# A change to a kernel

A Trainium2 kernel in Tile. Each change is traced through the code before it is run; then its result is given, and at the end why.

## The reference

~~~python
import jax, jax.numpy as jnp
from jax import lax
import numpy as np
D_MODEL = 1024
BATCH = 1
SEQ = 1024
DEPTH = 1
PLE_DIM = 256
EPS = 1e-6
GMLP_WIDTH = 1024
GMLP_GROUPS = 4
GMLP_GROUP_DIM = GMLP_WIDTH // GMLP_GROUPS
GMLP_CHUNK = 128
HGRN_HEADS = 8
HGRN_KEY_DIM = 128
HGRN_VAL_DIM = 128
HGRN_FORGET_WIDTH = HGRN_HEADS * HGRN_KEY_DIM
HGRN_WIDTH = HGRN_HEADS * HGRN_VAL_DIM
HGRN_CHUNK = 32
COL_SIZES = (GMLP_WIDTH, GMLP_WIDTH, GMLP_WIDTH, HGRN_FORGET_WIDTH, HGRN_FORGET_WIDTH, HGRN_WIDTH, HGRN_WIDTH, D_MODEL, D_MODEL)
IN_COLS = sum(COL_SIZES)
SPLIT_POINTS = tuple(int(c) for c in np.cumsum(COL_SIZES)[:-1])
kernel_name = "hybrid_gmlp_hgrn2_gated_block"
def rms_norm(x, g):
    xf = x.astype(jnp.float32)
    y = xf * lax.rsqrt(jnp.mean(xf * xf, axis=-1, keepdims=True) + EPS)
    return (y * g.astype(jnp.float32)).astype(x.dtype)
def layer_norm(x, g, b):
    xf = x.astype(jnp.float32)
    mu = jnp.mean(xf, axis=-1, keepdims=True)
    xc = xf - mu
    y = xc * lax.rsqrt(jnp.mean(xc * xc, axis=-1, keepdims=True) + EPS)
    return (y * g.astype(jnp.float32) + b.astype(jnp.float32)).astype(x.dtype)
def gmlp_spatial_gating(u, v, ln_g, ln_b, w_s, b_s):
    bsz, t, _ = u.shape
    n = t // GMLP_CHUNK
    v = layer_norm(v, ln_g, ln_b)
    v = v.reshape(bsz, n, GMLP_CHUNK, GMLP_GROUPS, GMLP_GROUP_DIM)
    causal = jnp.tril(jnp.ones((GMLP_CHUNK, GMLP_CHUNK), dtype=bool))
    w = jnp.where(causal[None], w_s, jnp.zeros_like(w_s))
    v = jnp.einsum('gts,bnsgc->bntgc', w, v) + b_s.T[:, :, None]
    return u * v.reshape(bsz, t, GMLP_WIDTH)
def hgrn2_chunked(q, k, g, v):
    bsz, t = q.shape[:2]
    n = t // HGRN_CHUNK
    def to_chunks(a):
        return a.reshape(bsz, n, HGRN_CHUNK, HGRN_HEADS, a.shape[-1]).transpose(1, 0, 3, 2, 4)
    qc, kc, gc, vc = to_chunks(q), to_chunks(k), to_chunks(g), to_chunks(v)
    causal = jnp.tril(jnp.ones((HGRN_CHUNK, HGRN_CHUNK), dtype=bool))[:, :, None]
    def step(state, inp):
        qb, kb, gb, vb = inp
        cum = jnp.cumsum(gb, axis=2)
        o_inter = jnp.einsum('bhtd,bhdv->bhtv', qb * jnp.exp(cum), state)
        diff = cum[:, :, :, None, :] - cum[:, :, None, :, :]
        decay = jnp.exp(jnp.where(causal, diff, -jnp.inf))
        scores = jnp.einsum('bhtd,bhsd,bhtsd->bhts', qb, kb, decay)
        o = o_inter + jnp.einsum('bhts,bhsv->bhtv', scores, vb)
        last = cum[:, :, -1:, :]
        state = jnp.exp(last[:, :, 0, :])[..., None] * state + jnp.einsum('bhsd,bhsv->bhdv', kb * jnp.exp(last - cum), vb)
        return state, o
    s0 = jnp.zeros((bsz, HGRN_HEADS, HGRN_KEY_DIM, HGRN_VAL_DIM), jnp.float32)
    _, o = lax.scan(step, s0, (qc, kc, gc, vc))
    return o.transpose(1, 0, 3, 2, 4).reshape(bsz, t, HGRN_HEADS, HGRN_VAL_DIM)
def setup_inputs(seed: int = 0) -> dict:
    key = jax.random.key(seed)
    ks = jax.random.split(key, 20)
    f32 = jnp.float32
    def nrm(k, shape, scale):
        return jax.random.normal(k, shape, f32) * scale
    return {
        "x": nrm(ks[0], (BATCH, SEQ, D_MODEL), 1.0),
        "p": nrm(ks[1], (DEPTH, BATCH, SEQ, PLE_DIM), 1.0),
        "w_in": nrm(ks[2], (DEPTH, D_MODEL, IN_COLS), D_MODEL ** -0.5),
        "gmlp_ln_g": 1.0 + nrm(ks[3], (DEPTH, GMLP_WIDTH), 0.05),
        "gmlp_ln_b": nrm(ks[4], (DEPTH, GMLP_WIDTH), 0.02),
        "gmlp_w_s": nrm(ks[5], (DEPTH, GMLP_GROUPS, GMLP_CHUNK, GMLP_CHUNK), 0.5 * GMLP_CHUNK ** -0.5),
        "gmlp_b_s": 1.0 + nrm(ks[6], (DEPTH, GMLP_GROUPS, GMLP_CHUNK), 0.05),
        "hgrn_lb_logits": nrm(ks[7], (DEPTH + 1, HGRN_FORGET_WIDTH), 0.5),
        "hgrn_norm_g": 1.0 + nrm(ks[8], (DEPTH, HGRN_HEADS, HGRN_VAL_DIM), 0.05),
        "w_branch_a": nrm(ks[9], (DEPTH, GMLP_WIDTH, D_MODEL), GMLP_WIDTH ** -0.5),
        "w_branch_b": nrm(ks[10], (DEPTH, HGRN_WIDTH, D_MODEL), HGRN_WIDTH ** -0.5),
        "w_out": nrm(ks[11], (DEPTH, D_MODEL, D_MODEL), D_MODEL ** -0.5),
        "g_pre": 1.0 + nrm(ks[12], (DEPTH, D_MODEL), 0.05),
        "g_post": 1.0 + nrm(ks[13], (DEPTH, D_MODEL), 0.05),
        "w_ple": nrm(ks[14], (DEPTH, PLE_DIM, D_MODEL), PLE_DIM ** -0.5),
        "w_ple_gate": nrm(ks[15], (DEPTH, D_MODEL, D_MODEL), D_MODEL ** -0.5),
        "b_ple_gate": nrm(ks[16], (DEPTH, D_MODEL), 0.02),
        "g_ple": 1.0 + nrm(ks[17], (DEPTH, D_MODEL), 0.05),
    }
def reference(x, p, w_in, gmlp_ln_g, gmlp_ln_b, gmlp_w_s, gmlp_b_s, hgrn_lb_logits, hgrn_norm_g,
              w_branch_a, w_branch_b, w_out, g_pre, g_post, w_ple, w_ple_gate, b_ple_gate, g_ple):
    bsz, t, _ = x.shape
    lower_bounds = jnp.cumsum(jax.nn.softmax(hgrn_lb_logits.astype(jnp.float32), axis=0), axis=0)
    for i in range(DEPTH):
        h = rms_norm(x, g_pre[i])
        proj = h @ w_in[i]
        u, v, z_a, q, f, inp, z_b, a_a, a_b = jnp.split(proj, SPLIT_POINTS, axis=-1)
        y_a = gmlp_spatial_gating(jax.nn.gelu(u, approximate=False), jax.nn.gelu(v, approximate=False),
                                  gmlp_ln_g[i], gmlp_ln_b[i], gmlp_w_s[i], gmlp_b_s[i])
        y_a = (y_a * jax.nn.silu(z_a)) @ w_branch_a[i]
        lb = lower_bounds[i]
        forget = lb + (1.0 - lb) * jax.nn.sigmoid(f.astype(jnp.float32))
        k_in = (1.0 - forget).reshape(bsz, t, HGRN_HEADS, HGRN_KEY_DIM)
        log_f = jnp.log(forget).reshape(bsz, t, HGRN_HEADS, HGRN_KEY_DIM)
        q_h = (jax.nn.silu(q.astype(jnp.float32)) * (HGRN_KEY_DIM ** -0.5)).reshape(bsz, t, HGRN_HEADS, HGRN_KEY_DIM)
        v_h = inp.astype(jnp.float32).reshape(bsz, t, HGRN_HEADS, HGRN_VAL_DIM)
        o = hgrn2_chunked(q_h, k_in, log_f, v_h)
        o = rms_norm(o, hgrn_norm_g[i]).reshape(bsz, t, HGRN_WIDTH).astype(x.dtype)
        y_b = (o * jax.nn.silu(z_b)) @ w_branch_b[i]
        merged = jax.nn.sigmoid(a_a) * y_a + jax.nn.sigmoid(a_b) * y_b
        x = x + rms_norm(merged @ w_out[i], g_post[i])
        e = p[i].astype(x.dtype) @ w_ple[i]
        gate = jax.nn.sigmoid(x @ w_ple_gate[i] + b_ple_gate[i])
        x = x + rms_norm(e * gate, g_ple[i])
    return x
_first_inputs = setup_inputs
def setup_inputs(seed=0):
    import zlib
    import numpy as np
    out = dict(_first_inputs(seed))
    spreads = {}
    factors = {}
    for name, (base, spread) in spreads.items():
        noise = np.random.default_rng([zlib.crc32(name.encode()), seed]).standard_normal(out[name].shape)
        drawn = base * np.exp(spread * noise) if base else spread * noise
        out[name] = __import__('jax').numpy.asarray(drawn.astype(out[name].dtype))
    for name, factor in factors.items():
        out[name] = (out[name] * factor).astype(out[name].dtype)
    return out
_narrow_inputs = setup_inputs
def setup_inputs(seed=0):
    out = dict(_narrow_inputs(seed))
    wider = {'gmlp_ln_g': 12.0, 'gmlp_ln_b': 12.0, 'gmlp_b_s': 3.9, 'b_ple_gate': 12.0}
    for name, times in wider.items():
        mean = out[name].mean()
        out[name] = (mean + times * (out[name] - mean)).astype(out[name].dtype)
    return out
_drawn_inputs = setup_inputs
def setup_inputs(seed=0):
    import zlib
    import numpy as np
    out = dict(_drawn_inputs(seed))
    spreads = {}
    factors = {}
    for name, (base, spread) in spreads.items():
        noise = np.random.default_rng([zlib.crc32(name.encode()), seed]).standard_normal(out[name].shape)
        drawn = base * np.exp(spread * noise) if base else spread * noise
        out[name] = __import__('jax').numpy.asarray(drawn.astype(out[name].dtype))
    for name, factor in factors.items():
        out[name] = (out[name] * factor).astype(out[name].dtype)
    return out
~~~

## The kernel

This version passes the check below. Parts that the changes do not touch are left out, as marked.

~~~python
from contextlib import ExitStack
import concourse.bass as bass
import concourse.tile as tile
from concourse import mybir
from concourse.masks import make_identity
from concourse._compat import with_exitstack
F32 = mybir.dt.float32
F32R = mybir.dt.float32r
I32 = mybir.dt.int32
U8 = mybir.dt.uint8
AF = mybir.ActivationFunctionType
ALU = mybir.AluOpType
AX = mybir.AxisListType
P = 128
T = 1024
D = 1024
NK = D // P
NT = T // P
NH = 8
# ... lines 20 to 27 stand in the diff
QSCALE = 128.0 ** -0.5
COL_U, COL_V, COL_ZA, COL_Q, COL_F, COL_I, COL_ZB, COL_AA, COL_AB = range(0, 9 * 1024, 1024)
@with_exitstack
def hybrid_block(
    ctx: ExitStack,
    tc: tile.TileContext,
# ... lines 34 to 37 left out
    gmlp_ln_b: bass.AP,
    gmlp_w_s: bass.AP,
    gmlp_b_s: bass.AP,
# ... lines 41 to 52 left out
):
# ... lines 54 to 56 left out
    w_ple, w_ple_gate, gmlp_w_s = w_ple[0], w_ple_gate[0], gmlp_w_s[0]
    def pool(name, **kw):
        stack = ExitStack()
        return stack, stack.enter_context(tc.tile_pool(name=name, **kw))
    base = ctx.enter_context(tc.tile_pool(name="base", bufs=1))
    dram = ctx.enter_context(tc.tile_pool(name="dram", bufs=1, space=bass.MemoryType.DRAM))
    psd = ctx.enter_context(tc.tile_pool(name="psd", bufs=4, space=bass.MemoryType.PSUM))
    pss = ctx.enter_context(tc.tile_pool(name="pss", bufs=4, space=bass.MemoryType.PSUM))
    wst, wp = pool("wp", bufs=2)
    b_sp = [dram.tile([P, T], F32, name=f"b_sp{j}") for j in range(8)]
    ga_sp = [dram.tile([P, T], F32, name=f"ga_sp{j}") for j in range(8)]
    bf_sp = [dram.tile([P, 2, T], F32, name=f"bf_sp{j}") for j in range(4)]
    v_sp = [dram.tile([P, 8, P], F32, name=f"v_sp{j}") for j in range(8)]
    f_sp = [dram.tile([P, T], F32, name=f"f_sp{j}") for j in range(8)]
# ... lines 71 to 77 stand in the diff
    wo_sp = {n: dram.tile([P, 4, 512], F32, name=f"wo_{n}") for n in ("t1", "t2", "t3", "t4")}
    e_sp = [dram.tile([P, 2, D], F32, name=f"e_sp{t}") for t in range(NT // 2)]
    gb_sp = [dram.tile([P, T], F32, name=f"gb_sp{j}") for j in range(8)]
    ident = base.tile([P, P], F32, name="ident")
    cst, cp = pool("consts", bufs=1)
    sst, sp = pool("setup", bufs=1)
# ... lines 84 to 91 left out
    def small():
        return pss.tile([P, 512], F32, tag="small", name="small")
    for _ in range(WARM):
        wps = small()
        nc.tensor.matmul(out=wps, lhsT=warm[:, 0:P], rhs=warm, start=True, stop=True)
    def transpose(o, i):
        n = i.shape[0]
        nc.tensor.transpose(out=o, in_=i, identity=ident[:n, :n])
    def rsqrt(pl, v, n, tag):
# ... lines 101 to 103 left out
        nc.vector.tensor_scalar(out=y.bitcast(I32), in0=v.bitcast(I32), scalar1=-0.5,
                                scalar2=float(0x5F3759DF), op0=ALU.mult, op1=ALU.add)
        nc.vector.tensor_scalar(out=vh, in0=v, scalar1=-0.5, scalar2=None, op0=ALU.mult)
        for _ in range(3):
# ... lines 108 to 112 left out
            nc.vector.scalar_tensor_tensor(out=y, in0=a, scalar=1.5, in1=y, op0=ALU.add, op1=ALU.mult)
        return y
    def rms_scale(pl, ssq, n, width, tag):
        v = pl.tile([P, n], F32, tag=f"{tag}m", name=f"{tag}m")
        nc.vector.tensor_scalar(out=v, in0=ssq, scalar1=1.0 / width, scalar2=EPS, op0=ALU.mult, op1=ALU.add)
        return rsqrt(pl, v, n, tag)
    def split(hi, lo, src):
        nc.scalar.copy(out=hi, in_=src)
        nc.vector.tensor_tensor(out=lo, in0=src, in1=hi.bitcast(F32), op=ALU.subtract)
    def split_dve(hi, lo, src):
        nc.vector.tensor_copy(out=hi, in_=src)
        nc.vector.tensor_tensor(out=lo, in0=src, in1=hi.bitcast(F32), op=ALU.subtract)
    def weight_load(src):
        raw = wp.tile([P, NK, P], F32, tag="raw", name="raw", bufs=RAWS)
        nc.sync.dma_start(out=raw, in_=src.rearrange("(k p) c -> p k c", p=P))
        return raw
    def unit(k):
        return [wp.tile([P, 512], F32R, tag=n, name=n, bufs=UNITS).rearrange("p (k c) -> p k c", k=k)
                for n in ("hi", "lo")]
    def weight_split(raw, splitter):
        parts = []
        for kh in range(2):
            parts.append(unit(4))
            splitter(*parts[-1], raw[:, 4 * kh:4 * kh + 4, :])
        return (lambda k: parts[k // 4][0][:, k % 4, :]), (lambda k: parts[k // 4][1][:, k % 4, :])
    def weights(src):
        return weight_split(weight_load(src), split)
    def accumulate(ps, w, act, parts):
# ... lines 141 to 159 left out
    def wide_load(w, kh, c0, pl=None, tag="raw"):
        raw = (pl or wp).tile([P, 4, 256], F32, tag=tag, name=tag, bufs=RAWS)
        nc.sync.dma_start(out=raw, in_=w[kh * 512:(kh + 1) * 512, c0:c0 + 256].rearrange("(k p) c -> p k c", p=P))
        return raw
    def units_of(a, splitter):
        parts = []
# ... lines 166 to 170 left out
        (ah, al), (hi, lo) = lhs, rhs
# ... lines 172 to 186 left out
    qg = cp.tile([P, NH], F32, name="qg")
# ... lines 188 to 190 left out
    ones = cp.tile([P, P], F32, name="ones")
    mask0 = cp.tile([P, 8, 16], U8, name="mask0")
    masks = {(H, d): cp.tile([P, 64 * (4 - d)], U8, name=f"mask{H}_{d}") for H in (2, 8) for d in (1, 2, 3)}
    dmask = cp.tile([P, 8, 32], U8, name="dmask")
# ... lines 195 to 197 left out
    for tp in range(4):
        nc.sync.dma_start(out=pins[:, 2 * tp:2 * tp + 2, :],
                          in_=p[tp * 256:(tp + 1) * 256, :].rearrange("(t p) c -> p t c", p=P))
        if tp % 3 == 0:
            s = slice(tp // 3 * 512, tp // 3 * 512 + 512)
            raw = wp.tile([P, 2, 512], F32, tag="raw", name="raw", bufs=RAWS)
            nc.sync.dma_start(out=raw, in_=w_ple[:, s].rearrange("(k p) c -> p k c", p=P))
            split(*(a[:, :, s] for a in wple), raw)
        pt = small()
# ... lines 207 to 229 left out
    for quarter in range(4):
# ... lines 231 to 235 left out
        if quarter < 2:
            raw = wide_load(w_in, quarter, COL_I)
        ssq = sp.tile([P, 2], F32, name=f"ssq{quarter}")
        for i, t in enumerate(ts):
            sq = sp.tile([P, D], F32, tag="sq", name="sq")
# ... lines 241 to 247 left out
        for kp in range(NK // 2):
            pt = small()
# ... lines 250 to 252 left out
            for i in range(2):
                k = 2 * kp + i
                hi, lo = (a(k, q0, 256) for a in hT)
                src = pt[:, i * 256:(i + 1) * 256]
# ... lines 257 to 261 left out
    rows = kp.tile([32, P], F32, name="rows")
# ... lines 263 to 302 left out
    for H in (2, 8):
# ... lines 304 to 314 left out
    def run(steps):
        for _ in steps:
            pass
# ... lines 318 to 336 left out
        nc.scalar.copy(out=r, in_=ps)
# ... lines 338 to 357 left out
    def token_pair(w0, c0, b, sink):
# ... lines 359 to 382 left out
        def result(i, half, banks, kept, own=False):
# ... lines 384 to 391 left out
        s1 = combine(a[0, 1], a[1, 1], ALU.add, room("S"))
        prod(last, a[1, 0], b["b21"])
        result(0, 0, last, p1)
        s2 = combine(s1, a[0, 0], ALU.subtract, room("S2"))
        prod(chain, s2, b["t2"], True)
        u2 = keep(chain)
        prod(b5, s1, b["t1"])
        s3 = combine(a[0, 0], a[0, 1], ALU.subtract, s1)
        prod(chain, s3, b["t3"], True)
        u3 = keep(chain)
        s4 = combine(a[1, 0], s2, ALU.subtract, s2)
        prod(b4, a[1, 1], b["t4"])
        result(1, 1, b5, u3, True)
        prod(b5, s4, b["b22"], True)
# ... lines 406 to 408 left out
    sust, su = pool("sums", bufs=1)
    def join_tile(tag="q", bufs=4):
        return su.tile([P, 512], F32, tag=tag, name=tag, bufs=bufs)
    t4 = []
    def join(b, k):
        o = join_tile()
        nc.vector.tensor_tensor(out=o, in0=b[0][:, k, :].bitcast(F32), in1=b[1][:, k, :].bitcast(F32), op=ALU.add)
        return o
    def sums(k):
        b12, t1 = join(blk[0, 1], k), join(blk[0, 0], k)
        nc.vector.tensor_tensor(out=t1, in0=b12, in1=t1, op=ALU.subtract)
        split(t_blk[0][0][:, k, :], t_blk[0][1][:, k, :], t1)
        t2 = join(blk[1, 1], k)
        nc.vector.tensor_tensor(out=b12, in0=t2, in1=b12, op=ALU.subtract)
        split(t_blk[2][0][:, k, :], t_blk[2][1][:, k, :], b12)
        nc.vector.tensor_tensor(out=t2, in0=t2, in1=t1, op=ALU.subtract)
        split(t_blk[1][0][:, k, :], t_blk[1][1][:, k, :], t2)
        t4.append(join_tile("t4", 4))
        b21 = join(blk[1, 0], k)
        nc.vector.tensor_tensor(out=t4[k], in0=b21, in1=t2, op=ALU.subtract)
# ... lines 429 to 434 left out
    t4_blk = slot(xp, "x01", [P, 4, 512], "t3")
    for k in range(4):
        split(t4_blk[0][:, k, :], t4_blk[1][:, k, :], t4[k])
    sust.close()
    h_blocks = {"b11": blk[0, 0], "b21": blk[1, 0], "b22": blk[1, 1], "t4": t4_blk,
                "t1": t_blk[0], "t2": t_blk[1], "t3": t_blk[2]}
    token_pair(COL_I, 512, h_blocks, to_heads)
    wst2, wk = pool("w_out_sums", bufs=1)
    for k in range(4):
# ... lines 444 to 449 left out
        for n, t in (("t1", t12[:, 0]), ("t2", t12[:, 1]), ("t3", t34[:, 0]), ("t4", t34[:, 1])):
            nc.gpsimd.dma_start(out=wo_sp[n][:, k, :], in_=t)
    def gelu_norm(c0, g, r):
        nc.scalar.activation(out=r, in_=r, func=AF.Gelu)
        to_norm(c0, g, r)
    token_pair(COL_V, 0, h_blocks, gelu_norm)
    wst2.close()
    kst, kp = pool("sp_setup", bufs=1)
# ... lines 458 to 464 stand in the diff
    nc.vector.tensor_copy(out=wT.rearrange("p g t -> p (g t)"), in_=pw)
    nc.gpsimd.affine_select(out=wT, in_=wT, pattern=[[0, 4], [1, P]], compare_op=ALU.is_ge,
                            fill=0.0, base=0, channel_multiplier=-1)
    nc.gpsimd.dma_start(out=wT_sp, in_=wT)
# ... lines 469 to 476 stand in the diff
    for half in range(2):
        pb = small()
        for i in range(4):
            j = 4 * half + i
            g = j // 2
            nc.tensor.matmul(out=pb[:, i * P:(i + 1) * P], lhsT=lnb[:, j * P:(j + 1) * P],
                             rhs=rs[:, g * P:(g + 1) * P], start=True, stop=False)
            nc.tensor.matmul(out=pb[:, i * P:(i + 1) * P], lhsT=ones[0:1, :],
                             rhs=bs[:, g * P:(g + 1) * P], start=False, stop=True)
# ... lines 486 to 490 left out
    var = tk.tile([P, 8], F32, name="var")
    for n in range(8):
        nc.vector.bn_aggr(out=mv[:, n, :], in_=stats[:, n, :, :])
    nc.vector.tensor_scalar(out=var, in0=mv[:, :, 1], scalar1=EPS, scalar2=None, op0=ALU.add)
    nc.vector.tensor_copy(out=rv, in_=rsqrt(tk, var, 8, "ln"))
# ... lines 496 to 521 stand in the diff
                     lambda a: a.rearrange("p (b two) -> p b two", two=2)[:, :, 1])
        nc.vector.tensor_tensor(out=pairs0, in0=even(K), in1=odd(Qp), op=ALU.mult)
        yield
        def pair_level(l, G):
            H = 1 << l
            nb = 64 // H
            n = T // (2 * H)
            qv = Qp.rearrange("p (b two h) -> p b two h", two=2, h=H)
            kv = K.rearrange("p (b two h) -> p b two h", two=2, h=H)
            gv = G.rearrange("p (b two) -> p b two", two=2)
            if l:
                pl = small()
                for c in range(8):
                    for b in range(nb):
# ... lines 536 to 557 stand in the diff
            gv = G.rearrange("p (b j) -> p b j", j=4)
            X = gp.tile([P, n, 6, H], F32, tag="X", name="X")
            W = gp.tile([P, n, 2], F32, tag="W", name="W")
            Gn = gp.tile([P, n], F32, tag=f"Gq{H}", name=f"Gq{H}")
            def g(j, w=1):
                return gv[:, :, j:j + w].broadcast_to([P, n, H]) if w == 1 else \
                    gv[:, :, j:j + w].unsqueeze(3).broadcast_to([P, n, w, H])
            nc.scalar.copy(out=X[:, :, 0:3, :], in_=qv[:, :, 1:4, :])
            nc.vector.tensor_tensor(out=X[:, :, 3:5, :], in0=qv[:, :, 2:4, :], in1=g(1, 2), op=ALU.mult)
            nc.vector.tensor_tensor(out=X[:, :, 5, :], in0=X[:, :, 4, :], in1=g(1), op=ALU.mult)
            yield
            w = 8 // H
            pl = small()[:, 0:384]
            for c in range(8):
                for b in range(4):
                    i = 4 * c + b
# ... lines 574 to 579 stand in the diff
            nc.vector.tensor_tensor(out=Gn, in0=gv[:, :, 0], in1=W[:, :, 0], op=ALU.mult)
            yield
            plv = pl.rearrange("p (b j h) -> p b j h", j=6, h=H)
            nv = near.rearrange("p c (b j h) -> p (c b) j h", j=4, h=H)
            for d, j0 in ((1, 0), (2, 3), (3, 5)):
                nc.vector.copy_predicated(
# ... lines 586 to 645 stand in the diff
            o = po[c // 4][:, (c % 4) * P:(c % 4 + 1) * P]
# ... lines 647 to 673 stand in the diff
        return w.rearrange("(k two p) c -> two p k c", two=2, p=P)
    def product(o, a, b, onto=False):
        wh, wl = unit(4)
        split(wh, wl, a)
        for k in range(4):
            for i, (w, x_) in enumerate(((wh, b[1]), (wh, b[0]), (wl, b[0]))):
# ... lines 680 to 684 left out
    def keep(src):
        o = quarter_tile()
        nc.scalar.copy(out=o, in_=src)
        return o
    def pair(a11, a21, a12, a22, b, post, out=None, mid=None):
        chain, b4, b5, last = (big() for _ in range(4))
        def sum_tile(tag):
            return pp.tile([P, 4, P], F32, tag=tag, name=tag, bufs=1)
        def result(i, half, x_, y, room):
            o = out(i, half) if out else room
            nc.vector.tensor_tensor(out=o, in0=x_, in1=y, op=ALU.add)
            post(i, half, o)
        product(chain, a11, b["b11"])
        p1 = keep(chain)
        yield
        s1 = combine(a21, a22, ALU.add, sum_tile("S"))
        product(b4, a22, b["t4"])
        yield
        if mid:
            mid()
        s2 = combine(s1, a11, ALU.subtract, sum_tile("S2"))
        product(chain, s2, b["t2"], True)
        u2 = keep(chain)
        yield
        product(b5, s1, b["t1"])
        yield
        s3 = combine(a11, a21, ALU.subtract, s1)
        product(chain, s3, b["t3"], True)
        u3 = keep(chain)
        yield
        s4 = combine(a12, s2, ALU.subtract, s2)
        product(last, a12, b["b21"])
        result(1, 1, b5, u3, quarter_tile())
        yield
        product(b5, s4, b["b22"], True)
# ... lines 720 to 722 left out
        yield
    def weight_pair(w, c0, b, post):
        yield from weight_product(pair_load(w, c0), b, post)
    def pair_load(w, c0):
        r = []
        for half in w:
            r.append(wp.tile([P, 4, 256], F32, tag="raw", name="raw", bufs=RAWS))
# ... lines 730 to 735 left out
    def fill(tag, src, shape, name):
        b = slot(*at(tag), shape, name)
        n = shape[1] // 2
        for k in (0, n):
            raw = wp.tile([P, n, shape[2]], F32, tag="raw", name="raw", bufs=RAWS)
            nc.sync.dma_start(out=raw, in_=src[:, k:k + n, :])
            split(*(a[:, k:k + n, :] for a in b), raw)
        return b
    h_blocks = {"b11": blk[0, 0], "b21": blk[1, 0], "b22": blk[1, 1], "t4": t4_blk,
                "t1": t_blk[0], "t2": t_blk[1], "t3": t_blk[2]}
    w_in_halves = row_halves(w_in)
    def reload(src, half):
        o = quarter_tile()
        nc.sync.dma_start(out=o, in_=src[:, half * 512:(half + 1) * 512])
        return o
    def stored(dst, half, q):
        nc.gpsimd.dma_start(out=dst[:, half * 512:(half + 1) * 512], in_=q)
    def projection(kind, jp):
        def forget(i, half, q):
            h = 2 * jp + i
            nc.scalar.activation(out=q, in_=q, func=AF.Sigmoid)
            nc.scalar.activation(out=q, in_=q, func=AF.Identity, scale=oml[:, h:h + 1], bias=lb[:, h:h + 1])
            stored(f_sp[h], half, q)
        def query(i, half, q):
            nc.scalar.activation(out=q, in_=q, func=AF.Silu)
            stored(q_sp[2 * jp + i], half, q)
        def gate_of(dst):
            def post(i, half, q):
                nc.scalar.activation(out=q, in_=q, func=AF.Sigmoid)
                stored(dst[2 * jp + i], half, q)
            return post
        def unit_u(i, half, q):
            nc.scalar.activation(out=q, in_=q, func=AF.Gelu)
            stored(u_sp[2 * jp + i], half, q)
        def mix_b(i, half, q):
            nc.scalar.activation(out=q, in_=q, func=AF.Silu)
            nc.vector.tensor_tensor(out=q, in0=q, in1=reload(b_sp[2 * jp + i], half), op=ALU.mult)
# ... lines 773 to 779 stand in the diff
            vt = v.rearrange("p (n t) -> p n t", n=4)
            nc.sync.dma_start(out=vt, in_=vn_sp[jp][:, 4 * half:4 * half + 4, i * P:(i + 1) * P])
            for n in range(4):
                nc.scalar.activation(out=vt[:, n, :], in_=vt[:, n, :], func=AF.Identity,
                                     scale=rv[:, 4 * half + n:4 * half + n + 1], bias=mu_r[:, 4 * half + n:4 * half + n + 1])
            nc.scalar.activation(out=q, in_=q, func=AF.Silu)
            pt = small()
            for n in range(4):
                nc.tensor.matmul(out=pt[:, n * P:(n + 1) * P], lhsT=vt[:, n, :], rhs=wT_j, start=True, stop=True)
            nc.vector.scalar_tensor_tensor(out=vt, in0=pt.rearrange("p (n t) -> p n t", n=4), scalar=ln_g[:, j:j + 1],
                                           in1=badd_j[:, i, :].unsqueeze(1).broadcast_to([P, 4, P]),
                                           op0=ALU.mult, op1=ALU.add)
            nc.vector.tensor_tensor(out=q, in0=q, in1=v, op=ALU.mult)
# ... lines 793 to 809 stand in the diff
            nc.sync.dma_start(out=badd_j, in_=badd_sp[:, 2 * jp:2 * jp + 2, :])
        c0, post = {"F": (COL_F, forget), "Q": (COL_Q, query), "U": (COL_U, unit_u), "ZA": (COL_ZA, mix_a),
                    "ZB": (COL_ZB, mix_b), "AA": (COL_AA, gate_of(ga_sp)), "AB": (COL_AB, gate_of(gb_sp))}[kind]
        return weight_pair(w_in_halves, c0 + jp * 256, h_blocks, post)
    order = ("F0 Q0 U0 ZA0 F1 Q1 U1 ZA1 U2 ZA2 F2 Q2 ZB0 U3 ZA3 F3 Q3 AA0 ZB1 AA1 AA2 AA3 ZB2 AB0 AB1 AB2 ZB3 AB3").split()
# ... lines 815 to 851 stand in the diff
    for n, tag in (("b11", "x00"), ("t4", "x01"), ("t2", "t1"), ("t1", "t0"), ("t3", "t2"), ("b21", "x10"), ("b22", "x11")):
        if n in PARTED:
            a_blocks[n] = slot(*at(tag), [P, 4, 512], f"a_{n}")
            for part, src in zip(a_blocks[n], af_parts[n]):
                nc.sync.dma_start(out=part.bitcast(F32), in_=src)
        else:
            a_blocks[n] = fill(tag, af_sp[n], [P, 4, 512], f"a_{n}")
    mst, mp = pool("merged", bufs=1)
# ... lines 860 to 864 left out
    for jp in range(4):
        def post_a(i, half, q):
            j = 2 * jp + i
            nc.vector.tensor_tensor(out=merged(j, half), in0=pairs_of(q), in1=pairs_of(reload(ga_sp[j], half)),
                                    op=ALU.mult)
        if jp:
            first = pair_load(row_parity(w_branch_a), jp * 256)
        run(weight_product(first, a_blocks, post_a))
    first = weight_load(cols(w_branch_b, 0, 0))
    B = [fill(tag, bf_sp[k], [P, 2, T], f"B{k}") for k, tag in enumerate(("x00", "x01", "t1", "t0"))]
# ... lines 875 to 878 left out
    for j in range(8):
        py = dense_tile()
        w = weight_split(first, split)
        for parts in ((((0, 512),), ((512, 512),)) if j == 7 else (((0, 512), (512, 512)),)):
            accumulate(py, w, (B_part(0), B_part(1)), parts)
        if j < 7:
            first = weight_load(cols(w_branch_b, 0, j + 1))
        if j < 3:
            n, tag = (("b11", "t2"), ("t4", "x10"), ("t2", "x11"))[j]
            o_blocks[n] = fill(tag, wo_sp[n] if j else wo[0][:, :, 0:512], [P, 4, 512], f"wo_{n}")
        for half in range(2):
            q = reload(gb_sp[j], half)
            nc.vector.tensor_tensor(out=q, in0=py[half], in1=q, op=ALU.mult)
            nc.vector.tensor_tensor(out=merged(j, half), in0=pairs_of(q), in1=merged(j, half), op=ALU.add)
    def rest_of_blocks():
        for n, tag, src in (("t1", "x00", wo_sp["t1"]), ("t3", "x01", wo_sp["t3"]),
                            ("b21", "t1", wo[1][:, :, 0:512]), ("b22", "t0", wo[1][:, :, 512:1024])):
            o_blocks[n] = fill(tag, src, [P, 4, 512], f"wo_{n}")
    op = pp
    x1 = [mt[t // 4][:, t // 2 % 2, :, :].rearrange("p k t -> p (k t)")[:, t % 2 * D:(t % 2 + 1) * D] for t in range(NT)]
    gpo = mp.tile([P, D], F32, name="gpo")
    nc.sync.dma_start(out=gpo, in_=g_post.partition_broadcast(P)[:, 0, :])
    def sum_squares(src, tag):
# ... lines 902 to 908 stand in the diff
    def x1_norm(t):
        xt = [reload(x[t * P:(t + 1) * P, :], half) for half in range(2)]
        r = rms_scale(op, sum_squares(x1[t], "po"), 1, D, "post")
        nc.vector.scalar_tensor_tensor(out=x1[t], in0=x1[t], scalar=r[:, 0:1], in1=gpo, op0=ALU.mult, op1=ALU.mult)
        for half in range(2):
            s = x1[t][:, half * 512:(half + 1) * 512]
            nc.vector.tensor_tensor(out=s, in0=s, in1=xt[half], op=ALU.add)
    def x1T(t):
        tag = ("x01h", "x01l", "t1h", "t1l")[t % 4]
        parts = at(tag)[0].tile([P, 2, 8, P], F32R, tag=tag, name="x1T")
        for g in range(2):
            pt = small()
            for i in range(4):
                k = 4 * g + i
                transpose(pt[:, i * P:(i + 1) * P], x1[t][:, k * P:(k + 1) * P])
            split(*(parts[:, n, 4 * g:4 * g + 4, :] for n in range(2)), pt.rearrange("p (k t) -> p k t", k=4))
        return parts
    for tp in range(4):
        m = mt[tp // 2][:, tp % 2, :, :]
        run(pair(m[:, 0:4, 0:P], m[:, 0:4, P:2 * P], m[:, 4:8, 0:P], m[:, 4:8, P:2 * P], o_blocks,
# ... lines 929 to 931 left out
        if tp == 3:
            wg = []
            for k, tag in enumerate(("t2", "x10", "x11", "x00")):
                wg.append(fill(tag, w_ple_gate[2 * k * P:(2 * k + 2) * P, :].rearrange("(k p) c -> p k c", p=P),
# ... lines 936 to 941 left out
    gpl, bbc = ([quarter_tile() for _ in range(2)] for _ in range(2))
    for h in range(2):
        s = slice(h * 512, (h + 1) * 512)
        nc.sync.dma_start(out=bbc[h], in_=b_ple_gate.partition_broadcast(P)[:, 0, s])
        nc.sync.dma_start(out=gpl[h], in_=g_ple.partition_broadcast(P)[:, 0, s])
    def gate(parts, t, pieces):
        ps = dense_tile() if len(pieces) == 2 else None
        out = []
        for c0, n in pieces:
            o = ps[c0 // 512] if ps is not None else small()[:, 0:n]
            for k in range(NK):
                wh, wl = (a[:, k % 2, c0:c0 + n] for a in wg[k // 2])
                nc.tensor.matmul(out=o, lhsT=parts[:, 1, k, :], rhs=wh, start=(k == 0), stop=False)
                nc.tensor.matmul(out=o, lhsT=parts[:, 0, k, :], rhs=wl, start=False, stop=False)
                nc.tensor.matmul(out=o, lhsT=parts[:, 0, k, :], rhs=wh, start=False, stop=(k == NK - 1))
            out.append(o)
        return out
    xT.append(x1T(1))
    for t in range(NT):
# ... lines 961 to 964 left out
        if t + 2 < NT:
            xT.append(x1T(t + 2))
        e, gt = (wp.tile([P, D], F32, tag="raw", name="gt", bufs=RAWS) for _ in range(2))
        nc.sync.dma_start(out=e, in_=e_sp[t // 2][:, t % 2, :])
        s2 = op.tile([P, 3], F32, tag="pl2", name="pl2", bufs=2)
        ssq = op.tile([P, 1], F32, tag="pl1", name="pl1", bufs=2)
        for i, (c0, n) in enumerate(pieces):
            s = slice(c0, c0 + n)
            row = slice(c0 % 512, c0 % 512 + n)
# ... lines 974 to 980 stand in the diff
        r = rms_scale(op, ssq, 1, D, "ple")
        for h in range(2):
            s = slice(h * 512, (h + 1) * 512)
            nc.vector.scalar_tensor_tensor(out=x1[t][:, s], in0=gt[:, s], scalar=r[:, 0:1], in1=x1[t][:, s],
                                           op0=ALU.mult, op1=ALU.add)
# ... lines 986 to 992 left out
_INS = ['x', 'p', 'w_in', 'gmlp_ln_g', 'gmlp_ln_b', 'gmlp_w_s', 'gmlp_b_s', 'hgrn_lb_logits', 'hgrn_norm_g',
        'w_branch_a', 'w_branch_b', 'w_out', 'g_pre', 'g_post', 'w_ple', 'w_ple_gate', 'b_ple_gate', 'g_ple']
_OUTS = [((1, 1024, 1024), 'float32')]
def kernel(**inputs):
# ... lines 997 to 999 left out
    from concourse import mybir as _mybir
    from concourse.bass_utils import run_bass_kernel_spmd as _run
    nc = _bacc.Bacc("TRN2", target_bir_lowering=False, num_devices=1)
    arrays, args = {}, []
    for name in _INS:
        a = _np.ascontiguousarray(inputs[name])
        arrays[f"in_{name}_dram"] = a
        args.append(nc.dram_tensor(f"in_{name}_dram", a.shape, _mybir.dt.from_np(a.dtype), kind="ExternalInput").ap())
    for i, (shape, dtype) in enumerate(_OUTS):
        dt = _mybir.dt.from_np(_np.dtype(dtype))
        args.append(nc.dram_tensor(f"out_{i}_dram", shape, dt, kind="ExternalOutput").ap())
# ... lines 1011 to 1014 left out
~~~

## The check

Each version is built for the chip and then run in the instruction-level simulator with its race detector on. The run must end, and the outputs must be finite and agree with the reference within bounds. A version can fail by a data race, a semaphore race, a deadlock, NaN or inf, wrong values, a read of memory that it has not written, or a refusal by the build. The simulator fills memory that was never written with NaN and refuses most reads of bytes that still belong to an earlier tile. Tile gives a tile its slot at its first write; tiles of one tag take their slots in the order in which the code first writes them, while other ready work may be reordered; a deadlock over slots is found when the kernel is built.

## Change 1, to the kernel above

~~~diff
--- before.py
+++ after.py
@@ -20,8 +20,7 @@
 RAWS = 3
 UNITS = 5
 QS = 8
-HEAD_RATE = 1.62
-PART_RATE = 1.3
+QX = 2
 PARTED = ("b11", "t2", "t3", "b22")
 WARM = 4
 EPS = 1e-6
@@ -71,7 +70,7 @@
     q_sp = [dram.tile([P, T], F32, name=f"q_sp{j}") for j in range(8)]
     u_sp = [dram.tile([P, T], F32, name=f"u_sp{j}") for j in range(8)]
     vn_sp = [dram.tile([P, 8, 256], F32, name=f"vn_sp{j}") for j in range(4)]
-    af_sp = {n: dram.tile([P, 4, 512], F32, name=f"af_{n}") for n in ("b11", "b21", "b22", "t1", "t2", "t3", "t4")}
+    af_sp = {n: dram.tile([P, 4, 512], F32, name=f"af_{n}") for n in ("b21", "t1", "t4")}
     af_parts = {n: [dram.tile([P, 4, 512], F32, name=f"af_{n}{m}") for m in "hl"] for n in PARTED}
     wT_sp = dram.tile([P, 4, P], F32, name="wT_sp")
     badd_sp = dram.tile([P, 8, P], F32, name="badd_sp")
@@ -458,7 +457,7 @@
     wT = kp.tile([P, 4, P], F32, name="wT")
     badd = kp.tile([P, 8, P], F32, name="badd")
     ws = kp.tile([P, 4, P], F32, name="ws")
-    nc.sync.dma_start(out=ws, in_=gmlp_w_s.rearrange("g t s -> t g s"))
+    nc.gpsimd.dma_start(out=ws, in_=gmlp_w_s.rearrange("g t s -> t g s"))
     pw = small()
     for g in range(4):
         transpose(pw[:, g * P:(g + 1) * P], ws[:, g, :])
@@ -469,8 +468,8 @@
     lnb = kp.tile([1, D], F32, name="lnb")
     bs = kp.tile([1, 512], F32, name="bs")
     rs = kp.tile([1, 512], F32, name="rs")
-    nc.sync.dma_start(out=lnb, in_=gmlp_ln_b)
-    nc.sync.dma_start(out=bs, in_=gmlp_b_s.rearrange("o g t -> o (g t)"))
+    nc.gpsimd.dma_start(out=lnb, in_=gmlp_ln_b)
+    nc.gpsimd.dma_start(out=bs, in_=gmlp_b_s.rearrange("o g t -> o (g t)"))
     pr = small()
     nc.tensor.matmul(out=pr[0:1, :], lhsT=ones[:, 0:1], rhs=wT.rearrange("p g t -> p (g t)"), start=True, stop=True)
     nc.vector.tensor_copy(out=rs, in_=pr[0:1, :])
@@ -496,26 +495,34 @@
     nc.vector.scalar_tensor_tensor(out=mu_r, in0=mv[:, :, 0], scalar=-1.0, in1=rv, op0=ALU.mult, op1=ALU.mult)
     tst.close()
     pst, pp = pool("posts", bufs=1)
-    def quarter_tile(tag="q", bufs=QS):
-        return pp.tile([P, 512], F32, tag=tag, name=tag, bufs=bufs)
+    rooms = [0, []]
+    def quarter_tile(dtype=F32):
+        rooms[0] += 1
+        if rooms[1] and rooms[0] % 5 == 0:
+            return rooms[1][0].tile([P, 512], dtype, tag="qx", name="qx", bufs=QX)
+        return pp.tile([P, 512], dtype, tag="q", name="q", bufs=QS)
     gst, gp = pool("hgrn", bufs=1)
+    rooms[1].append(gp)
     sc = gp.tile([P, 8, P], F32, name="sc")
     near = gp.tile([P, 8, 32], F32, name="near")
     for x_ in (sc, near):
         nc.gpsimd.memset(x_, 0.0)
+    pending = []
+    def load_head(h):
+        r = []
+        for tag, src in (("F", f_sp[h]), ("Q", q_sp[h])):
+            r.append(gp.tile([P, T], F32, tag=tag, name=tag))
+            nc.sync.dma_start(out=r[-1], in_=src)
+        return r
     def head(h):
-        F, Q = (gp.tile([P, T], F32, tag=n, name=n) for n in "FQ")
-        V = gp.tile([P, 8, P], F32, tag="V", name="V")
-        for t, src in ((F, f_sp[h]), (Q, q_sp[h]), (V, v_sp[h])):
-            nc.sync.dma_start(out=t, in_=src)
-        yield
+        F, Q = load_head(h)
         K = gp.tile([P, T], F32, tag="K", name="K")
         Qp = gp.tile([P, T], F32, tag="Qp", name="Qp")
         nc.scalar.activation(out=K, in_=F, func=AF.Copy, bias=1.0, scale=-1.0)
         nc.vector.tensor_tensor(out=Qp, in0=Q, in1=F, op=ALU.mult)
-        yield
+        while pending:
+            pending.pop()()
         nc.vector.tensor_tensor(out=Q, in0=Q, in1=K, op=ALU.mult)
-        yield
         early = gp.tile([P, 8, P], F32, tag="st", name="early").rearrange("p c d -> p (c d)")
         pairs0 = early[:, 0:512]
         even, odd = (lambda a: a.rearrange("p (b two) -> p b two", two=2)[:, :, 0],
@@ -536,22 +543,20 @@
                         s0 = c * P + 2 * H * b
                         nc.tensor.matmul(out=pl[2 * H * b:2 * H * b + H, c * H:(c + 1) * H], lhsT=K[:, s0:s0 + H],
                                          rhs=Qp[:, s0 + H:s0 + 2 * H], start=True, stop=True)
+                yield
                 for b in range(nb):
                     s0 = 2 * H * b
                     nc.scalar.copy(out=sc[s0:s0 + H, :, s0 + H:s0 + 2 * H],
                                    in_=pl[s0:s0 + H, 0:8 * H].rearrange("p (c t) -> p c t", c=8))
-                yield
             nc.vector.tensor_tensor(out=qv[:, :, 1, :], in0=qv[:, :, 1, :],
                                     in1=gv[:, :, 0].unsqueeze(2).broadcast_to([P, n, H]), op=ALU.mult)
-            if not l:
-                yield
             nc.vector.tensor_tensor(out=kv[:, :, 0, :], in0=kv[:, :, 0, :],
                                     in1=gv[:, :, 1].unsqueeze(2).broadcast_to([P, n, H]), op=ALU.mult)
             Gn = gp.tile([P, n], F32, tag=f"G{l}", name=f"G{l}") if l else early[:, 512:1024]
             nc.vector.tensor_tensor(out=Gn, in0=gv[:, :, 0], in1=gv[:, :, 1], op=ALU.mult)
             yield
             return Gn
-        def quad_level(H, G):
+        def quad_level(H, G, more=None, then=None):
             n = T // (4 * H)
             qv = Qp.rearrange("p (b j h) -> p b j h", j=4, h=H)
             kv = K.rearrange("p (b j h) -> p b j h", j=4, h=H)
@@ -574,6 +579,8 @@
                     nc.tensor.matmul(out=pl[32 * b:32 * b + 32, c * 48:(c + 1) * 48], lhsT=K[:, i * 32:(i + 1) * 32],
                                      rhs=X[:, i * w:(i + 1) * w, :, :].rearrange("p b j h -> p (b j h)"),
                                      start=True, stop=True)
+            if more:
+                more()
             nc.vector.tensor_tensor(out=qv[:, :, 1, :], in0=qv[:, :, 1, :], in1=g(0), op=ALU.mult)
             nc.vector.tensor_tensor(out=W[:, :, 1], in0=gv[:, :, 2], in1=gv[:, :, 3], op=ALU.mult)
             nc.vector.tensor_tensor(out=W[:, :, 0], in0=gv[:, :, 1], in1=W[:, :, 1], op=ALU.mult)
@@ -586,60 +593,59 @@
                     out=nv[:, :, d:4, :].rearrange("p b j h -> p b (j h)"),
                     mask=masks[H, d].rearrange("p (b x) -> p b x", b=8 * w),
                     data=plv[:, :, j0:j0 + 4 - d, :].rearrange("p b j h -> p b (j h)"))
-            yield
+            if then:
+                then()
             nc.vector.tensor_tensor(out=qv[:, :, 2, :], in0=X[:, :, 3, :], in1=g(0), op=ALU.mult)
             nc.vector.tensor_tensor(out=qv[:, :, 3, :], in0=X[:, :, 5, :], in1=g(0), op=ALU.mult)
-            yield
             nc.vector.tensor_tensor(out=kv[:, :, 0:2, :], in0=kv[:, :, 0:2, :],
                                     in1=W.unsqueeze(3).broadcast_to([P, n, 2, H]), op=ALU.mult)
             nc.vector.tensor_tensor(out=kv[:, :, 2, :], in0=kv[:, :, 2, :], in1=g(3), op=ALU.mult)
             yield
             return Gn
         G = yield from pair_level(0, F)
-        G = yield from quad_level(2, G)
-        pd = small()
-        for b in range(4):
-            rows = slice(32 * b, 32 * b + 32)
-            nc.tensor.matmul(out=pd[rows, 0:256], lhsT=ones[:, 0:32],
-                             rhs=Q.rearrange("p (c b t) -> p c b t", c=8, b=4)[:, :, b, :], start=True, stop=True)
-            nc.tensor.matmul(out=pd[rows, 256:384], lhsT=ones[:, 0:32],
-                             rhs=pairs0.rearrange("p (c b t) -> p c b t", c=8, b=4)[:, :, b, :], start=True, stop=True)
-        yield
-        nc.vector.copy_predicated(out=near.rearrange("p c (t two) -> p c t two", two=2)[:, :, :, 1], mask=mask0,
-                                  data=pd[:, 256:384].rearrange("p (c t) -> p c t", c=8))
-        nc.vector.copy_predicated(out=near, mask=dmask, data=pd[:, 0:256].rearrange("p (c t) -> p c t", c=8))
-        yield
-        G = yield from quad_level(8, G)
-        for b in range(4):
-            rows = slice(32 * b, 32 * b + 32)
-            nc.scalar.copy(out=sc[rows, :, 32 * b:32 * b + 32], in_=near[rows])
+        V = gp.tile([P, 8, P], F32, tag="F", name="V")
+        nc.sync.dma_start(out=V, in_=v_sp[h])
+        pd = []
+        def diagonals():
+            pd.append(small())
+            for b in range(4):
+                rows = slice(32 * b, 32 * b + 32)
+                nc.tensor.matmul(out=pd[0][rows, 0:256], lhsT=ones[:, 0:32],
+                                 rhs=Q.rearrange("p (c b t) -> p c b t", c=8, b=4)[:, :, b, :], start=True, stop=True)
+                nc.tensor.matmul(out=pd[0][rows, 256:384], lhsT=ones[:, 0:32],
+                                 rhs=pairs0.rearrange("p (c b t) -> p c b t", c=8, b=4)[:, :, b, :], start=True, stop=True)
+        def diagonals_in():
+            nc.vector.copy_predicated(out=near.rearrange("p c (t two) -> p c t two", two=2)[:, :, :, 1], mask=mask0,
+                                      data=pd[0][:, 256:384].rearrange("p (c t) -> p c t", c=8))
+            nc.vector.copy_predicated(out=near, mask=dmask, data=pd[0][:, 0:256].rearrange("p (c t) -> p c t", c=8))
+        def near_in():
+            for b in range(4):
+                rows = slice(32 * b, 32 * b + 32)
+                nc.scalar.copy(out=sc[rows, :, 32 * b:32 * b + 32], in_=near[rows])
+        G = yield from quad_level(2, G, diagonals, diagonals_in)
+        G = yield from quad_level(8, G, None, near_in)
         G = yield from pair_level(5, G)
         G = yield from pair_level(6, G)
         Kt = gp.tile([P, 8, P], F32, tag="Q", name="Kt")
+        pt = [small(), small()]
+        for c in range(8):
+            transpose(pt[c // 4][:, c % 4 * P:(c % 4 + 1) * P], K[:, c * P:(c + 1) * P])
+        yield
         for g in range(2):
-            pt = small()
-            for i in range(4):
-                c = 4 * g + i
-                transpose(pt[:, i * P:(i + 1) * P], K[:, c * P:(c + 1) * P])
-            nc.scalar.copy(out=Kt[:, 4 * g:4 * g + 4, :].rearrange("p c d -> p (c d)"), in_=pt)
+            nc.scalar.copy(out=Kt[:, 4 * g:4 * g + 4, :].rearrange("p c d -> p (c d)"), in_=pt[g])
         yield
         st = gp.tile([P, 8, P], F32, tag="st", name="st")
-        for g in range(2):
-            pu = small()
-            n = 4 if g == 0 else 3
-            for i in range(n):
-                nc.tensor.matmul(out=pu[:, i * P:(i + 1) * P], lhsT=Kt[:, 4 * g + i, :], rhs=V[:, 4 * g + i, :],
-                                 start=True, stop=True)
-            yield
-            for i in range(n):
-                c = 4 * g + i
-                if c == 0:
-                    nc.vector.tensor_copy(out=st[:, 0, :], in_=pu[:, 0:P])
-                else:
-                    nc.vector.scalar_tensor_tensor(out=st[:, c, :], in0=st[:, c - 1, :], scalar=G[:, c:c + 1],
-                                                   in1=pu[:, i * P:(i + 1) * P], op0=ALU.mult, op1=ALU.add)
-            yield
-        oN = gp.tile([P, 8, P], F32, tag="K", name="oN")
+        pu = [small(), small()]
+        for c in range(7):
+            nc.tensor.matmul(out=pu[c // 4][:, c % 4 * P:(c % 4 + 1) * P], lhsT=Kt[:, c, :], rhs=V[:, c, :],
+                             start=True, stop=True)
+        yield
+        nc.vector.tensor_copy(out=st[:, 0, :], in_=pu[0][:, 0:P])
+        for c in range(1, 7):
+            nc.vector.scalar_tensor_tensor(out=st[:, c, :], in0=st[:, c - 1, :], scalar=G[:, c:c + 1],
+                                           in1=pu[c // 4][:, c % 4 * P:(c % 4 + 1) * P], op0=ALU.mult, op1=ALU.add)
+        yield
+        oN = gp.tile([P, 8, P], F32, tag="X", name="oN")
         ossq = gp.tile([P, 8], F32, tag="ossq", name="ossq")
         po = [small(), small()]
         for c in range(8):
@@ -647,27 +653,27 @@
             nc.tensor.matmul(out=o, lhsT=sc[:, c, :], rhs=V[:, c, :], start=True, stop=(c == 0))
             if c:
                 nc.tensor.matmul(out=o, lhsT=Qp[:, c * P:(c + 1) * P], rhs=st[:, c - 1, :], start=False, stop=True)
-            if c == 3:
-                yield
+        yield
         for g in range(2):
             nc.scalar.activation(out=oN[:, 4 * g:4 * g + 4, :].rearrange("p c v -> p (c v)"), in_=po[g],
                                  func=AF.Square)
         yield
         nc.vector.tensor_reduce(out=ossq, in_=oN, axis=AX.X, op=ALU.add)
         r = rms_scale(gp, ossq, 8, P / QSCALE ** 2, "on")
-        yield
         for g in range(2):
             nc.vector.tensor_tensor(out=oN[:, 4 * g:4 * g + 4, :], in0=po[g].rearrange("p (c v) -> p c v", c=4),
                                     in1=r[:, 4 * g:4 * g + 4].unsqueeze(2).broadcast_to([P, 4, P]), op=ALU.mult)
         yield
-        z = gp.tile([P, T], F32, tag="F", name="z")
-        for g in range(2):
-            pt = small()
-            for i in range(4):
-                transpose(pt[:, i * P:(i + 1) * P], oN[:, 4 * g + i, :])
-            nc.scalar.activation(out=z[:, g * 512:(g + 1) * 512], in_=pt, func=AF.Copy, scale=qg[:, h:h + 1])
-        nc.gpsimd.dma_start(out=b_sp[h], in_=z)
-        yield
+        pt = [small(), small()]
+        for c in range(8):
+            transpose(pt[c // 4][:, c % 4 * P:(c % 4 + 1) * P], oN[:, c, :])
+        yield
+        def finish():
+            z = gp.tile([P, T], F32, tag="st", name="z")
+            for g in range(2):
+                nc.scalar.activation(out=z[:, g * 512:(g + 1) * 512], in_=pt[g], func=AF.Copy, scale=qg[:, h:h + 1])
+            nc.gpsimd.dma_start(out=b_sp[h], in_=z)
+        pending.append(finish)
     def row_halves(w):
         return w.rearrange("(two k p) c -> two p k c", two=2, p=P)
     def row_parity(w):
@@ -773,7 +779,14 @@
             nc.gpsimd.dma_start(out=bf_sp[jp][:, i, half * 512:(half + 1) * 512], in_=q)
         ya = {}
         def spill(n, t):
-            nc.gpsimd.dma_start(out=af_sp[n][:, jp, :], in_=t)
+            if n not in PARTED:
+                nc.gpsimd.dma_start(out=af_sp[n][:, jp, :], in_=t)
+                return
+            hi = quarter_tile(F32R)
+            nc.scalar.copy(out=hi, in_=t)
+            nc.vector.tensor_tensor(out=t.bitcast(F32R), in0=t, in1=hi.bitcast(F32), op=ALU.subtract)
+            nc.gpsimd.dma_start(out=af_parts[n][0][:, jp, :], in_=hi.bitcast(F32))
+            nc.gpsimd.dma_start(out=af_parts[n][1][:, jp, :], in_=t)
         def mix_a(i, half, q):
             j = 2 * jp + i
             v = quarter_tile()
@@ -793,17 +806,14 @@
             y = ya[i, half] = reload(u_sp[j], half)
             nc.vector.tensor_tensor(out=y, in0=y, in1=q, op=ALU.mult)
             if (i, half) != (0, 1):
-                spill(f"b{i + 1}{half + 1}", y)
                 return
             t1 = quarter_tile()
             sum_t1(nc.vector, t1, ya[0, 0], y)
-            spill("t1", t1)
             sum_t3(nc.vector, y, y, ya[1, 1])
-            spill("t3", y)
             t2, t4_ = quarter_tile(), quarter_tile()
             sum_t24(nc.vector, t2, t4_, ya[1, 0], ya[1, 1], t1)
-            spill("t2", t2)
-            spill("t4", t4_)
+            for n, t in (("t1", t1), ("b21", ya[1, 0]), ("t4", t4_), ("b11", ya[0, 0]), ("t3", y), ("t2", t2), ("b22", ya[1, 1])):
+                spill(n, t)
         if kind == "ZA":
             wT_j, badd_j = (pp.tile(shape, F32, tag=n, name=n) for n, shape in (("wTj", [P, P]), ("baddj", [P, 2, P])))
             nc.sync.dma_start(out=wT_j, in_=wT_sp[:, jp, :])
@@ -815,37 +825,16 @@
     def all_heads():
         for h in range(NH):
             yield from head(h)
-    def parted():
-        todo = [(n, k) for n in PARTED for k in (0, 2)]
-        raws = []
-        for i in range(len(todo) + 1):
-            if i < len(todo):
-                n, k = todo[i]
-                raws.append(gp.tile([P, 2, 512], F32, tag="FQ"[i % 2], name="raw"))
-                nc.sync.dma_start(out=raws[i], in_=af_sp[n][:, k:k + 2, :])
-                yield
-            if i:
-                n, k = todo[i - 1]
-                parts = [gp.tile([P, 2, 512], F32R, tag=t, name=t) for t in (("K", "Qp"), ("V", "st"))[i % 2]]
-                split(*parts, raws[i - 1])
-                yield
-                for a, dst in zip(parts, af_parts[n]):
-                    nc.gpsimd.dma_start(out=dst[:, k:k + 2, :], in_=a.bitcast(F32))
-                yield
-    credit = 0.0
+        while pending:
+            pending.pop()()
+        yield
     side = all_heads()
     for n, name in enumerate(order):
-        if n == 25:
-            assert next(side, 0) == 0
-            side = parted()
         for _ in projection(name[:-1], int(name[-1])):
-            if n < 2:
-                continue
-            credit += HEAD_RATE if n < 25 else PART_RATE
-            while credit >= 1:
-                credit -= 1
+            if n > 1:
                 next(side, 0)
-    run(side)
+        assert n < 25 or not pending
+    rooms[1].clear()
     gst.close()
     first = pair_load(row_parity(w_branch_a), 0)
     a_blocks = {}
@@ -902,7 +891,7 @@
         s2 = op.tile([P, 2], F32, tag=f"{tag}2", name=f"{tag}2", bufs=2)
         ssq = op.tile([P, 1], F32, tag=f"{tag}1", name=f"{tag}1", bufs=2)
         for h in range(2):
-            sq = quarter_tile("s", 1)
+            sq = quarter_tile()
             nc.scalar.activation(out=sq, in_=src[:, h * 512:(h + 1) * 512], func=AF.Square, accum_out=s2[:, h:h + 1])
         nc.vector.tensor_tensor(out=ssq, in0=s2[:, 0:1], in1=s2[:, 1:2], op=ALU.add)
         return ssq
@@ -974,7 +963,7 @@
             nc.vector.tensor_tensor(out=gt[:, s], in0=pg[i], in1=bbc[c0 // 512][:, row], op=ALU.add)
             nc.scalar.activation(out=gt[:, s], in_=gt[:, s], func=AF.Sigmoid)
             nc.vector.tensor_tensor(out=gt[:, s], in0=gt[:, s], in1=e[:, s], op=ALU.mult)
-            sq = quarter_tile("s", 1)
+            sq = quarter_tile()
             nc.scalar.activation(out=sq[:, 0:n], in_=gt[:, s], func=AF.Square, accum_out=s2[:, i:i + 1])
             nc.vector.tensor_tensor(out=gt[:, s], in0=gt[:, s], in1=gpl[c0 // 512][:, row], op=ALU.mult)
         nc.vector.tensor_reduce(out=ssq, in_=s2[:, 0:len(pieces)], axis=AX.X, op=ALU.add)
~~~

### Trace

1. The hunks, in order.
 - Constants: `HEAD_RATE` and `PART_RATE` go, `QX = 2` comes.
 - `af_sp` shrinks to b21, t1, t4.
 - The `ws`, `lnb` and `bs` loads move to gpsimd.
 - `quarter_tile` sends every fifth call to tag `qx` in pool `gp`.
 - `head` has fewer yields. V goes to tag F, oN to tag X, z to tag st. Pairs of `small()` banks live across yields, and `finish` is deferred through `pending`.
 - `quad_level` takes callbacks.
 - `spill` writes hi/lo parts itself, and all spills move to the end of `mix_a`.
 - `parted` and `run(side)` go; one `next(side, 0)` follows each projection yield.
 - `rooms[1].clear()` comes before `gst.close()`.
 - Tag `s` goes, and its tiles use `q`.

2. Do the three moved loads stay legal? Each is a plain F32 copy from DRAM to SBUF. The Trainium skill's DMA page allows plain copies from the GpSimd queue. Their readers wait through Tile's tracking. Legal.

3. Space. `gp` loses tag V (4096 bytes) and gains `qx` at 2 x 2048. `pp` loses `s` (2048). X is T/(4H)*6*H = 1536 floats = 6144 bytes, so oN (4096) fits under it; z and V match their slots. The total falls by 2048 bytes.

4. With `run(side)` gone, do the heads finish? Yields in the new `head`: after pairs0, 1. `pair_level(0)`, 1 (2). Each `quad_level`, after X, after Gn and at the end, 3 (5, 8). `pair_level(5)` and `(6)`, 2 each (10, 12). Kt transposes and copies (13, 14). pu (15), st (16), po (17), Square (18), scaling (19), transposes (20). Eight heads give 160, and `all_heads` adds one after the last `finish`: call 161 completes everything.

5. Steps supplied. `pair` shows seven yields: after p1, b4, u2, b5, u3, result(1,1) and at the end. Lines 720 to 722 are left out. The old version needed 32 yields per head, 256 and then the end, by n = 25. 23 projections x 7 = 161 steps x 1.62 = 260 passes its assert, while six yields would give 138 x 1.62 = 223 and fail it. So at least seven exist. New: n = 2..24 gives 161 calls, exactly enough. The last `finish` is traced in the final step of n = 24.

6. Are the DRAM inputs of each head stored before its load is traced? Head h starts in call 20h+1. Head 0: call 1, n = 2, after F0 Q0. Head 2: call 41, n = 7, after F1 Q1 (4, 5). Head 4: call 81, n = 13, after F2 Q2 (10, 11). Head 6: call 121, n = 19, after F3 Q3 (15, 16). With eight yields per projection these become n = 7, 12 and 17, still later.

7. Is b_sp written before `mix_b` reloads it? ZB0 is n = 12, 70 calls earlier, and head 1 finishes in call 41. ZB1 is n = 18, 112 against 81. ZB2 is n = 22, 140 against 121. ZB3 is n = 26, 161 against 161. All are written in time. The new assert holds: `pending.append(finish)` and the pop fall inside one `next`, so `pending` is empty at every projection end.

8. Slots of `head`. V takes tag F after `pair_level(0, F)` returned, and that level's Gn sits in `early[:, 512:1024]`, so nothing reads F later. Its successor, the next head's F, waits for the po matmuls on V. Kt takes Q after `diagonals` has read Q. K's last readers are the Kt transposes, and oN no longer needs its slot. oN takes X after `quad_level(8)` read X[:, :, 5]. z takes st after the po matmuls read `st[:, c - 1, :]`. The next `early` is first written after z and waits for its DMA, which depends on nothing later. No cycle.

9. Does `finish` see the right objects? `pt` is local to that head's frame and last bound to the output transposes; `h` likewise. `while pending: pending.pop()()` runs in the next head before `early` is written. Closed.

10. PSUM tag `small`, four banks. Largest demand: pu (2) then po (2). po's matmuls need st, which needs only pu. A `mix_a` bank between them is consumed by its own vector op. pl and pd make 2. The pending pt pair is read before any new `small()` of the next head, since level 0 takes none. pu[1] column block 3 is unwritten, and the scan stops at c = 6, block 2. No NaN is read.

11. Arithmetic order. `diagonals` runs after X's matmuls and reads Q*K and pairs0, neither altered by the level. `diagonals_in` follows the quad-2 predicated copies, as before. `near_in` follows the quad-8 ones and precedes po. In `pair_level` only the yields changed, one moved and one dropped; K and Qp are scaled after the matmuls read them. Values match.

12. New `spill`. `hi` is F32R from `nc.scalar.copy`; lo goes in place into `t.bitcast(F32R)` from `in0=t`, elementwise over the same addresses. Does destroying t harm a later sum? All sums are traced before the loop, and y becomes t3 while ya[0,0], ya[1,0] and ya[1,1] keep theirs. t1 and t3 were formerly spilled before `sum_t24`. Its body is left out; its arguments name t2 and t4_ as outputs. Each of the four PARTED names is written for jp 0..3 in both parts, and the other three names remain in `af_sp`, which `fill` reads. The bytes stored are those that `parted` made.

13. Tag `q` deadlock in ZA. Visible calls: p1, u2, u3, q11, then v and y per result (8), t1, t2, t4_, and four hi: 19. At t4_ the live ones are ya x 3, y, t1, t2, t4_ = 7. The first hi makes 8, within QS even if none went to `qx`. t1, b21 and t4 leave by plain DMA first, so later hi tiles have room.

14. Tag `qx`, two slots. A third tile comes ten calls after the first; trouble needs both predecessors held by something later. Positions 1, 6, 11: p1, y11, v; position 11 belongs to the last result, and p1's own result is over by then. 6, 11, 16: y11, v, hi; v is free. 8, 13, 18: y, t1, hi; t1 is spilled first. 9, 14, 19: v is free. 5, 10, 15: v is free. No cycle, provided the left-out results reuse p1, u2 and u3 as rooms, as `result(0, 0, last, p1)` in `token_pair` suggests.

15. Tail. Once gpl and bbc hold four `q` slots, `x1_norm` takes xt x 2 and one sq at a time: 7 of 8. sq is only written. In the gate loop one more tile is live. `rooms[1].clear()` precedes the close of `gp`, so no later tile goes to a closed pool.

16. Weighing: the riskiest new access is ZB3's reload of `b_sp[6]` and `b_sp[7]`, with the pacing exactly at 161 of 161. It is closed by `if n > 1: next(side, 0)` over seven yields, checked against the old assert. What remains open is the left-out results and `sum_t24`. The forecast is that the version passes.

Verdict before the run: it passes the check (chance of passing: 86 in 100).

### Result

The version passed the check. It also gave the right result on a Trainium2 chip.

## Why change 1 passed

A near version produced NaN or inf:

~~~text
NonfiniteError: b_sp7_76 has 65536 nan elements, 100%
~~~

From that version to this one:

~~~diff
--- before.py
+++ after.py
@@ -826,4 +826,7 @@
         for h in range(NH):
             yield from head(h)
+        while pending:
+            pending.pop()()
+        yield
     side = all_heads()
     for n, name in enumerate(order):
@@ -831,7 +834,5 @@
             if n > 1:
                 next(side, 0)
-    assert next(side, 0) == 0
-    while pending:
-        pending.pop()()
+        assert n < 25 or not pending
     rooms[1].clear()
     gst.close()
~~~

The easiest break is in the deferred `finish`, which alone writes `b_sp[h]`. Each head's `finish` is popped by the next head's `while pending:`, but head 7 has no successor. The loop now inside `all_heads`, followed by `yield`, pops it in the same `next(side, 0)` that appends it.

The printed `head` yields 20 times, so eight heads take 160 calls and call 161 writes `b_sp[7]`. With seven yields per projection, n = 2 to 24 makes 161 calls. ZB3 is n = 26 and starts after 168.

In the near version call 161 only appended the last `finish`. It was popped after the whole `for n, name in enumerate(order)` loop. ZB3's `mix_b` had by then traced `reload(b_sp[2 * jp + i], half)` with jp = 3, i = 1, ahead of any writer of those bytes. The message fits: `b_sp7` with 65536 NaN is 128 x 512, one half, all of it. The old `assert next(side, 0) == 0` tested that the generator had ended, not that `pending` was empty.

The deciding rules: in straight code, the dependency that Tile itself draws for a read can point only to a write that the code has already issued (from the code's order and the message), and unwritten memory is NaN (the stated check). That ZB3's reload is the instruction that raised the error is likely; the message names only the tensor.

The trace in hindsight. The forecast was right. Steps 4 and 7 decided it: the last `finish` is traced in call 161, ahead of ZB3. Step 7 is false at "ZB3 is n = 26, 161 against 161": n = 2 to 25 is 24 projections, so 168 calls precede ZB3. Step 16 repeats it, "the pacing exactly at 161 of 161"; there are seven calls to spare. Step 16 also credits only `if n > 1: next(side, 0)`, though the near version has that line and fails; the drain inside `all_heads` is what protects. Steps 5, 12, 13, 14, 15 and 16 rested partly on left-out lines; the pass settles that no slot deadlock exists and that the spilled parts are right.

To carry over. When a producer's last write is deferred to a callback that the next iteration runs, check who runs the final callback and that it is traced before the first reader of those bytes. A test that the generator is exhausted does not show this.
